# A change to a kernel

A Trainium2 kernel in Tile. Each change is traced through the code before it is run; then its result is given, and at the end why.

## The reference

~~~python
import numpy as np
def setup_inputs():
    m, k, n = 4096, 4096, 4096
    return {
        "a": np.random.randn(m, k).astype(np.float32),
        "b": np.random.randn(k, n).astype(np.float32),
        "bias": np.random.randn(n).astype(np.float32),
    }
def reference(a: np.ndarray, b: np.ndarray, bias: np.ndarray) -> np.ndarray:
    return np.tanh(np.matmul(a, b) + bias)
import numpy as _np_drawn
_drawn = setup_inputs
def setup_inputs():
    _np_drawn.random.seed(43460892)
    return _drawn()
~~~

## The kernel

This version passes the check below.

~~~python
from contextlib import ExitStack
import concourse.bass as bass
import concourse.tile as tile
from concourse import mybir
from concourse._compat import with_exitstack
from concourse.bass import ds
P = 128
QP = 32
NB = 512
NCW = 2 * NB
T = 16
TB = 4
TP = T // 2
fp32 = mybir.dt.float32
fp16 = mybir.dt.float16
ADD = mybir.AluOpType.add
SUB = mybir.AluOpType.subtract
MUL = mybir.AluOpType.mult
TANH = mybir.ActivationFunctionType.Tanh
COPY = mybir.ActivationFunctionType.Copy
PRODUCTS = {
    0: ("m2", "s2", "b11"),
    2: ("m5", "s5", "b22"),
    4: ("m3", "a11", "d3"),
    5: ("m1", "s1", "d1"),
    6: ("m4", "a22", "d4"),
    8: ("m6", "s6", "e6"),
    10: ("m7", "s7", "e7"),
}
SLOTS = 7
QUADS = ("a11", "a12", "a21", "a22")
@with_exitstack
def kernel_body(
    ctx: ExitStack,
    tc: tile.TileContext,
    a: bass.AP,
    b: bass.AP,
    bias: bass.AP,
    out: bass.AP,
):
    nc = tc.nc
    M, K = a.shape
    K2, N = b.shape
    assert (M, K, K2, N) == (4096, 4096, 4096, 4096)
    NC = N // NCW
    NP = M // (2 * P)
    KQ = K // 4
    singles = ctx.enter_context(tc.tile_pool(name="singles", bufs=1))
    bops = ctx.enter_context(tc.tile_pool(name="bops", bufs=1))
    quads = ctx.enter_context(tc.tile_pool(name="quads", bufs=2))
    sums = ctx.enter_context(tc.tile_pool(name="sums", bufs=3))
    wide = ctx.enter_context(tc.tile_pool(name="wide", bufs=8))
    temps = ctx.enter_context(tc.tile_pool(name="temps", bufs=2))
    outs = ctx.enter_context(tc.tile_pool(name="outs", bufs=3))
    psum = ctx.enter_context(tc.tile_pool(name="psum", bufs=1, space=bass.MemoryType.PSUM))
    dram = ctx.enter_context(tc.tile_pool(name="dram", bufs=1, space=bass.MemoryType.DRAM))
    ctx.enter_context(tc.manual_schedule())
    def tt(out_, in0, in1, op):
        nc.vector.tensor_tensor(out=out_, in0=in0, in1=in1, op=op)
    zeros = singles.tile([P, NB], fp16, name="zeros")
    bias_bc = singles.tile([P, NCW], fp32, name="bias_bc")
    scratch = [dram.tile([P, 4, T, P], fp16, name=f"scratch_{i}") for i in range(NP)]
    nc.vector.memset(zeros, 0.0)
    banks = [psum.tile([P, NB], fp32, name=f"ps_{i}", tag=f"ps_{i}") for i in range(8)]
    for ps in banks:
        nc.tensor.matmul(ps, zeros[:, :P], zeros, start=True, stop=True)
    def bank(n, s, what):
        two = items[n][2] is not None
        if what == "z":
            return banks[4 + 2 * (n % 2) + (s if two else 0)]
        return banks[(0 if what == "d" else 2) + (s if two else n % 2)]
    items = []
    for c in range(NC):
        order = list(range(NP)) if c % 2 == 0 else list(range(NP - 1, -1, -1))
        duo = tuple(order[:2])
        items += [(c, duo, 0, c > 0), (c, duo, 1, c > 0)]
        items += [(c, (i,), None, False) for i in order[2:-2]]
        duo = tuple(reversed(order[-2:]))
        if c < NC - 1:
            items += [(c, duo, 0, False), (c, duo, 1, False)]
        else:
            items += [(c, (i,), None, False) for i in order[-2:]]
    per = len(items) // NC
    early = {0, 1, *range(3, NP - 2, 2), NP - 2, NP - 1}
    def again(n):
        return items[n][3]
    def stays(n):
        return n + 2 < len(items) and items[n + 2][3]
    def natural(n):
        c, pairs, part, _ = items[n]
        return not again(n) and (c == 0 or (c == 1 and pairs[0] not in early))
    def kept(n):
        c, pairs, part, _ = items[n]
        return natural(n) and (c == 1 or pairs[0] in early)
    nat, aset = {}, {}
    def load_nat(n, r):
        c, pairs, part, _ = items[n]
        for u in range(2):
            if part is None:
                tl = wide.tile([P, 2, KQ], fp16, name="nat", tag="wide")
                for q in (0, 2, 1, 3):
                    src = a[ds((2 * pairs[0] + r) * P + u * 2 * QP, 2 * QP), ds(q * KQ, KQ)]
                    nc.gpsimd.dma_start(
                        out=tl[ds(q * QP, QP), :, :],
                        in_=src.rearrange("(mb p) k -> p mb k", p=QP),
                    )
            else:
                tl = wide.tile([P, 4, 2, TP * QP], fp16, name="nat", tag="wide")
                for q in (0, 2, 1, 3):
                    for h in range(2):
                        k0 = q * KQ + h * T * QP + part * TP * QP
                        src = a[ds((2 * pairs[u] + r) * P, P), ds(k0, TP * QP)]
                        nc.gpsimd.dma_start(
                            out=tl[ds(q * QP, QP), :, h, :],
                            in_=src.rearrange("(mb p) k -> p mb k", p=QP),
                        )
            nat[n, r, u] = tl
    def quad(n, name):
        if name not in aset[n]:
            aset[n][name] = quads.tile([P, T, P], fp16, name=name, tag=name)
        return aset[n][name]
    def turn(n, name, u):
        c, pairs, part, _ = items[n]
        r, h = int(name[1]) - 1, int(name[2]) - 1
        if part is None:
            src = nat[n, r, u][:, :, ds(h * T * QP, T * QP)]
            dst = quad(n, name)[:, :, ds(u * 2 * QP, 2 * QP)]
        else:
            src = nat[n, r, u][:, :, h, :]
            dst = quad(n, name)[:, ds(u * TP, TP), :]
        nc.vector.transpose(
            dst.rearrange("P t (mb p) -> P mb t p", p=QP),
            src.rearrange("P mb (t x) -> P mb t x", x=QP),
        )
    def stored(n, name):
        c, pairs, part, _ = items[n]
        i = QUADS.index(name)
        if part is None:
            return [(quad(n, name), scratch[pairs[0]][:, i, :, :])]
        return [
            (quad(n, name)[:, ds(s * TP, TP), :], scratch[p][:, i, ds(part * TP, TP), :])
            for s, p in enumerate(pairs)
        ]
    def keep(n, name):
        if kept(n):
            for here, there in stored(n, name):
                nc.sync.dma_start(out=there, in_=here)
    def fetch(n, name):
        for here, there in stored(n, name):
            nc.sync.dma_start(out=here, in_=there)
    def asum(n, name):
        s = aset[n]
        x, y = {
            "s2": ("a21", "a22"), "s5": ("a12", "a11"), "s1": ("a22", "a11"),
            "s6": ("a21", "a11"), "s7": ("a22", "a12"),
        }[name]
        over = {"s6": "a21", "s7": "a12"}.get(name)
        if over is None or stays(n):
            s[name] = sums.tile([P, T, P], fp16, name=name, tag="sum")
        else:
            s[name] = s[over]
        tt(s[name], s[x], s[y], SUB)
    bop, raw = {}, {}
    def new_bop(name, blk):
        bop[name, blk] = bops.tile([P, TB, NB], fp16, name=f"{name}_{blk}", tag=f"{name}_{blk}")
        return bop[name, blk]
    def load_b(dst, c, blk, h, j):
        for q in (0, 2, 1, 3):
            k0 = q * KQ + h * T * QP + blk * TB * QP
            src = b[ds(k0, TB * QP), ds(c * NCW + j * NB, NB)]
            nc.gpsimd.dma_start(
                out=dst[ds(q * QP, QP)], in_=src.rearrange("(t x) n -> x t n", x=QP)
            )
    def load_raw(name, c, blk):
        raw[name, blk] = wide.tile([P, TB, NB], fp16, name=name, tag="wide")
        load_b(raw[name, blk], c, blk, *((0, 1) if name == "b12" else (1, 0)))
    def load_op(name, c, blk):
        load_b(new_bop(name, blk), c, blk, *((0, 0) if name == "b11" else (1, 1)))
    def bsum(name, blk):
        x, y, op = {
            "d3": ("b12", "b22", ADD), "d1": ("b11", "b22", SUB), "d4": ("b11", "b21", ADD),
            "e6": ("b11", "b12", ADD), "e7": ("b21", "b22", ADD),
        }[name]
        x, y = (bop[i, blk] if (i, blk) in bop else raw[i, blk] for i in (x, y))
        tt(new_bop(name, blk), x, y, op)
    def load_bias(c):
        src = bias[ds(c * NCW, NCW)]
        nc.sync.dma_start(
            out=bias_bc, in_=bass.AP(tensor=src.tensor, offset=src.offset, ap=[[0, P], *src.ap])
        )
    state, asides = {}, {}
    def product(n, what, left, right):
        c, pairs, part, _ = items[n]
        for s, pair in enumerate(pairs):
            st = state.setdefault((n, s), {})
            where = {"m2": "z", "m5": "z", "m1": "z", "m7": "z", "m3": "c", "m4": "d", "m6": "v"}[what]
            st[where] = bank(n, s, where)
            ts_ = range(T) if part is None else range(TP)
            for i, t in enumerate(ts_):
                at = aset[n][left][:, t + s * TP, :]
                tb = t if part is None else part * TP + t
                bt = bop[right, tb // TB][:, tb % TB, :]
                nc.tensor.matmul(
                    st[where], at, bt,
                    start=what == "m2" and i == 0, stop=i == len(ts_) - 1,
                    skip_group_check=True,
                )
            after(n, s, what, st)
    def store(o, pair, r, c, j):
        nc.sync.dma_start(
            out=out[ds((2 * pair + r) * P, P), ds(c * NCW + j * NB, NB)], in_=o
        )
    def new_out():
        return outs.tile([P, NB], fp32, name="o", tag="o")
    def result(src, *where):
        o = new_out()
        nc.scalar.activation(o, src, TANH)
        store(o, *where)
    def after(n, s, what, st):
        c, pairs, part, _ = items[n]
        pair = pairs[s]
        first, last = part in (None, 0), part in (None, 1)
        if what == "m2":
            add21 = bias_bc[:, :NB] if first else asides[pair][0]
            add12 = bias_bc[:, NB:] if first else asides[pair][1]
            st["d"] = bank(n, s, "d")
            tt(st["d"], st["z"], add21, ADD)
            st["s"] = temps.tile([P, NB], fp32, name="s", tag="sc")
            tt(st["s"], st["z"], add12, SUB)
        elif what == "m5":
            st["c"] = bank(n, s, "c")
            tt(st["c"], st["z"], st["s"], SUB)
        elif what == "m3":
            if last:
                st["cs"] = temps.tile([P, NB], fp32, name="cs", tag="sc")
                nc.scalar.copy(st["cs"], st["c"])
                if not first:
                    tt(st["cs"], st["cs"], asides[pair][2], ADD)
                result(st["c"], pair, 0, c, 1)
            else:
                asides[pair] = [
                    tl[:, i]
                    for tl in (wide.tile([P, 2, NB], fp32, name="aside", tag="wide") for _ in range(2))
                    for i in range(2)
                ]
                nc.scalar.copy(asides[pair][1], st["c"])
        elif what == "m1":
            if last:
                st["v"] = bank(n, s, "v")
                tt(st["v"], st["cs"], st["z"], SUB)
            else:
                st["v"] = bank(n, s, "v")
                nc.scalar.activation(st["v"], st["z"], COPY, scale=-1.0)
        elif what == "m4":
            if last:
                st["ds"] = temps.tile([P, NB], fp32, name="ds", tag="ds")
                nc.scalar.copy(st["ds"], st["d"])
                if not first:
                    tt(st["ds"], st["ds"], asides[pair][3], ADD)
                result(st["d"], pair, 1, c, 0)
            else:
                nc.scalar.copy(asides[pair][0], st["d"])
        elif what == "m6":
            if last:
                result(st["v"], pair, 1, c, 1)
            else:
                nc.scalar.copy(asides[pair][2], st["v"])
        else:
            if last:
                o = new_out()
                tt(o, st["ds"], st["z"], SUB)
                nc.scalar.activation(o, o, TANH)
                store(o, pair, 0, c, 0)
            else:
                nc.scalar.activation(asides[pair][3], st["z"], COPY, scale=-1.0)
    work = {}
    def at_slot(slot, f, *args):
        work.setdefault(slot, []).append((f, args))
    def prepare(n):
        s0 = SLOTS * (n - 1)
        if again(n):
            at_slot(s0, lambda: aset[n].update((i, aset[n - 2][i]) for i in QUADS))
        elif natural(n):
            at_slot(s0 - 7, load_nat, n, 1)
            at_slot(s0 - 4, load_nat, n, 0)
            for name, at in (("a22", (0, 0)), ("a21", (2, 2)), ("a11", (3, 4)), ("a12", (5, 5))):
                for u in range(2):
                    at_slot(s0 + at[u], turn, n, name, u)
                at_slot(s0 + at[1], keep, n, name)
        else:
            for name, at in (("a22", 0), ("a21", 1), ("a11", 2), ("a12", 4)):
                at_slot(s0 + at, fetch, n, name)
        late = stays(n)
        at_slot(s0 + 4, asum, n, "s2")
        at_slot(s0 + 6, asum, n, "s5")
        at_slot(s0 + 9, asum, n, "s1")
        at_slot(s0 + (12 if late else 8), asum, n, "s6")
        at_slot(s0 + (15 if late else 13), asum, n, "s7")
    def change(c, part, n):
        s0 = SLOTS * n
        blks = (2 * part, 2 * part + 1)
        for i, blk in enumerate(blks):
            at_slot(s0 + 1, load_op, "b11", c, blk)
            at_slot(s0 + 3, load_op, "b22", c, blk)
            at_slot(s0 + (4 if part else -3), load_raw, "b12", c, blk)
            at_slot(s0 + (8 if part else -2), load_raw, "b21", c, blk)
            at_slot(s0 + 8 + i, bsum, "d3", blk)
            at_slot(s0 + 9 + i, bsum, "e6", blk)
            at_slot(s0 + 11 + i, bsum, "d1", blk)
            at_slot(s0 + 12 + i, bsum, "d4", blk)
            at_slot(s0 + 13 + i, bsum, "e7", blk)
    for n in range(len(items)):
        aset[n] = {}
        prepare(n)
    for c in range(NC):
        change(c, 0, per * c - 2)
        change(c, 1, per * c - 1)
        at_slot(SLOTS * (per * c - 1) + 3, load_bias, c)
    for slot in range(min(work), SLOTS * len(items) + 4):
        for f, args in work.get(slot, ()):
            f(*args)
        for pos, p in PRODUCTS.items():
            n, r = divmod(slot - pos, SLOTS)
            if r == 0 and 0 <= n < len(items):
                product(n, *p)
_INS = ['a', 'b', 'bias']
_OUTS = [((4096, 4096), 'float32')]
def kernel(**inputs):
    import numpy as _np
    import concourse.bacc as _bacc
    import concourse.tile as _tile
    from concourse import mybir as _mybir
    from concourse.bass_utils import run_bass_kernel_spmd as _run
    nc = _bacc.Bacc("TRN2", target_bir_lowering=False, num_devices=1)
    arrays, args = {}, []
    for name in _INS:
        a = _np.ascontiguousarray(inputs[name])
        if a.dtype.kind in "iu":
            a = a.astype(_np.int64)
        arrays[f"in_{name}_dram"] = a
        args.append(nc.dram_tensor(f"in_{name}_dram", a.shape, _mybir.dt.from_np(a.dtype), kind="ExternalInput").ap())
    for i, (shape, dtype) in enumerate(_OUTS):
        dt = _mybir.dt.from_np(_np.dtype(dtype))
        args.append(nc.dram_tensor(f"out_{i}_dram", shape, dt, kind="ExternalOutput").ap())
    with _tile.TileContext(nc) as tc:
        kernel_body(tc, *args)
    r = _run(nc, [arrays], core_ids=[0])
    got = tuple(r.results[0][f"out_{i}_dram"] for i in range(len(_OUTS)))
    return got[0]
~~~

## The check

Each version is built for the chip and then run in the instruction-level simulator with its race detector on. The run must end, and the outputs must be finite and agree with the reference within bounds. A version can fail by a data race, a semaphore race, a deadlock, NaN or inf, wrong values, a read of memory that it has not written, or a refusal by the build. The simulator fills memory that was never written with NaN and refuses most reads of bytes that still belong to an earlier tile. Tile gives a tile its slot at its first write; tiles of one tag take their slots in the order in which the code first writes them, while other ready work may be reordered; a deadlock over slots is found when the kernel is built.

## Change 1, to the kernel above

~~~diff
--- before.py
+++ after.py
@@ -11,8 +11,11 @@
 T = 16
 TB = 4
 TP = T // 2
+PLAIN = 3
+WARM = 8
 fp32 = mybir.dt.float32
 fp16 = mybir.dt.float16
+bf16 = mybir.dt.bfloat16
 ADD = mybir.AluOpType.add
 SUB = mybir.AluOpType.subtract
 MUL = mybir.AluOpType.mult
@@ -27,8 +30,12 @@
     8: ("m6", "s6", "e6"),
     10: ("m7", "s7", "e7"),
 }
+FIRST = {0: 0, 2: 6, 4: 2, 5: 4, 6: 5, 8: 8, 10: 10}
 SLOTS = 7
 QUADS = ("a11", "a12", "a21", "a22")
+ORDER = "ABCCBAABCCBAABCCBAABCCBA"
+ROWS = {"A": (0, 1), "B": (2, 3), "C": (4, 5)}
+CTILES = (("e7_2", "e6_2"), ("e7_3", "e6_3"))
 @with_exitstack
 def kernel_body(
     ctx: ExitStack,
@@ -58,12 +65,8 @@
     def tt(out_, in0, in1, op):
         nc.vector.tensor_tensor(out=out_, in0=in0, in1=in1, op=op)
     zeros = singles.tile([P, NB], fp16, name="zeros")
-    bias_bc = singles.tile([P, NCW], fp32, name="bias_bc")
+    ident = singles.tile([P, P], fp16, name="ident")
     scratch = [dram.tile([P, 4, T, P], fp16, name=f"scratch_{i}") for i in range(NP)]
-    nc.vector.memset(zeros, 0.0)
-    banks = [psum.tile([P, NB], fp32, name=f"ps_{i}", tag=f"ps_{i}") for i in range(8)]
-    for ps in banks:
-        nc.tensor.matmul(ps, zeros[:, :P], zeros, start=True, stop=True)
     def bank(n, s, what):
         two = items[n][2] is not None
         if what == "z":
@@ -73,15 +76,15 @@
     for c in range(NC):
         order = list(range(NP)) if c % 2 == 0 else list(range(NP - 1, -1, -1))
         duo = tuple(order[:2])
-        items += [(c, duo, 0, c > 0), (c, duo, 1, c > 0)]
-        items += [(c, (i,), None, False) for i in order[2:-2]]
+        if c > 0:
+            items += [(c, duo, 0, True), (c, duo, 1, True)]
+        items += [(c, (i,), None, False) for i in order[2 if c else PLAIN:-2]]
         duo = tuple(reversed(order[-2:]))
         if c < NC - 1:
             items += [(c, duo, 0, False), (c, duo, 1, False)]
         else:
             items += [(c, (i,), None, False) for i in order[-2:]]
-    per = len(items) // NC
-    early = {0, 1, *range(3, NP - 2, 2), NP - 2, NP - 1}
+    early = {*range(5, NP - 2, 2), NP - 2, NP - 1}
     def again(n):
         return items[n][3]
     def stays(n):
@@ -105,33 +108,40 @@
                         in_=src.rearrange("(mb p) k -> p mb k", p=QP),
                     )
             else:
-                tl = wide.tile([P, 4, 2, TP * QP], fp16, name="nat", tag="wide")
+                tl = wide.tile([P, 4, KQ // 2], fp16, name="nat", tag="wide")
                 for q in (0, 2, 1, 3):
-                    for h in range(2):
-                        k0 = q * KQ + h * T * QP + part * TP * QP
-                        src = a[ds((2 * pairs[u] + r) * P, P), ds(k0, TP * QP)]
-                        nc.gpsimd.dma_start(
-                            out=tl[ds(q * QP, QP), :, h, :],
-                            in_=src.rearrange("(mb p) k -> p mb k", p=QP),
-                        )
+                    src = a[ds((2 * pairs[u] + r) * P, P), ds(q * KQ + part * KQ // 2, KQ // 2)]
+                    nc.gpsimd.dma_start(
+                        out=tl[ds(q * QP, QP), :, :],
+                        in_=src.rearrange("(mb p) k -> p mb k", p=QP),
+                    )
             nat[n, r, u] = tl
     def quad(n, name):
         if name not in aset[n]:
             aset[n][name] = quads.tile([P, T, P], fp16, name=name, tag=name)
         return aset[n][name]
+    def transpose(dst, src, lowest):
+        nb = src.shape[2]
+        split = [(0, nb, "P mb b (t x) -> P mb b t x")]
+        if lowest:
+            split = [(0, 1, "P mb b (x t) -> P mb b t x"), (1, nb - 1, split[0][2])]
+        for b0, n, order in split:
+            if n:
+                nc.vector.transpose(
+                    dst[:, ds(b0 * TB, n * TB), :].rearrange(
+                        "P (b t) (mb p) -> P mb b t p", t=TB, p=QP
+                    ),
+                    src[:, :, ds(b0, n), :].rearrange(order, t=TB),
+                )
     def turn(n, name, u):
         c, pairs, part, _ = items[n]
         r, h = int(name[1]) - 1, int(name[2]) - 1
+        src = nat[n, r, u].rearrange("P mb (b h k) -> P mb b h k", h=2, k=TB * QP)[:, :, :, h, :]
         if part is None:
-            src = nat[n, r, u][:, :, ds(h * T * QP, T * QP)]
             dst = quad(n, name)[:, :, ds(u * 2 * QP, 2 * QP)]
         else:
-            src = nat[n, r, u][:, :, h, :]
             dst = quad(n, name)[:, ds(u * TP, TP), :]
-        nc.vector.transpose(
-            dst.rearrange("P t (mb p) -> P mb t p", p=QP),
-            src.rearrange("P mb (t x) -> P mb t x", x=QP),
-        )
+        transpose(dst, src, h == 0 and not part)
     def stored(n, name):
         c, pairs, part, _ = items[n]
         i = QUADS.index(name)
@@ -161,16 +171,21 @@
             s[name] = s[over]
         tt(s[name], s[x], s[y], SUB)
     bop, raw = {}, {}
+    side = bops.tile([P, TB, NCW], fp16, name="side", tag="side")
     def new_bop(name, blk):
-        bop[name, blk] = bops.tile([P, TB, NB], fp16, name=f"{name}_{blk}", tag=f"{name}_{blk}")
+        if blk == 0 and name in ("b11", "e6"):
+            bop[name, blk] = side[:, :, ds(0 if name == "b11" else NB, NB)]
+        else:
+            bop[name, blk] = bops.tile([P, TB, NB], fp16, name=f"{name}_{blk}", tag=f"{name}_{blk}")
         return bop[name, blk]
     def load_b(dst, c, blk, h, j):
+        off = b.offset + (2 * blk + h) * TB * QP * N + c * NCW + j * NB
+        dx, dt = (1, QP) if h or blk else (TB, 1)
         for q in (0, 2, 1, 3):
-            k0 = q * KQ + h * T * QP + blk * TB * QP
-            src = b[ds(k0, TB * QP), ds(c * NCW + j * NB, NB)]
-            nc.gpsimd.dma_start(
-                out=dst[ds(q * QP, QP)], in_=src.rearrange("(t x) n -> x t n", x=QP)
-            )
+            src = bass.AP(
+                tensor=b.tensor, offset=off + q * KQ * N, ap=[[dx * N, QP], [dt * N, TB], [1, NB]]
+            )
+            nc.gpsimd.dma_start(out=dst[ds(q * QP, QP)], in_=src)
     def load_raw(name, c, blk):
         raw[name, blk] = wide.tile([P, TB, NB], fp16, name=name, tag="wide")
         load_b(raw[name, blk], c, blk, *((0, 1) if name == "b12" else (1, 0)))
@@ -183,12 +198,60 @@
         }[name]
         x, y = (bop[i, blk] if (i, blk) in bop else raw[i, blk] for i in (x, y))
         tt(new_bop(name, blk), x, y, op)
+    bias_bc = singles.tile([P, NCW], fp32, name="bias_bc")
     def load_bias(c):
         src = bias[ds(c * NCW, NCW)]
         nc.sync.dma_start(
             out=bias_bc, in_=bass.AP(tensor=src.tensor, offset=src.offset, ap=[[0, P], *src.ap])
         )
+    def bias_parts():
+        x = bops.tile([2 * QP, 2, NB], fp32, name="x", tag="d1_1")
+        parts = bops.tile([2 * QP, 3, NB], bf16, name="parts", tag="d4_1")
+        pick = bops.tile([2 * QP, 2, P], bf16, name="pick", tag="e6_1")
+        nc.vector.memset(zeros, 0.0)
+        nc.vector.memset(ident, 1.0)
+        nc.vector.memset(x[:, 0], 0.0)
+        for j in range(2):
+            nc.scalar.dma_start(out=x[ds(j * QP, 1), 0], in_=bias[ds(j * NB, NB)].unsqueeze(0))
+        nc.vector.memset(pick, 0.0)
+        for j in range(2):
+            nc.vector.memset(pick[ds(j * QP, 1), j], 1.0)
+        return x, parts, pick
+    def split_bias(i, x, parts, pick):
+        if i == 0:
+            nc.vector.tensor_scalar(
+                out=parts[:, 0], in0=x[:, 0], scalar1=3e38, scalar2=-3e38,
+                op0=mybir.AluOpType.min, op1=mybir.AluOpType.max,
+            )
+            tt(x[:, 1], x[:, 0], parts[:, 0], SUB)
+        else:
+            nc.vector.tensor_copy(parts[:, 1], x[:, 1])
+            tt(parts[:, 2], x[:, 1], parts[:, 1], SUB)
+    def spread_bias(x, parts, pick):
+        for j in range(2):
+            ps = psum.tile([P, NB], fp32, name="spread", tag=f"ps_{1 + j}")
+            for i in range(3):
+                nc.tensor.matmul(ps, pick[:, j], parts[:, i], start=i == 0, stop=i == 2)
+            nc.scalar.copy(bias_bc[:, ds(j * NB, NB)], ps)
     state, asides = {}, {}
+    def last_product(n, left, right):
+        c, (pair,), part, _ = items[n]
+        st = state[n, 0]
+        halves = (
+            (st["v"], ds(0, NB // 2), nc.sync), (st["w"], ds(NB // 2, NB // 2), nc.scalar)
+        )
+        for to, half, queue in halves:
+            for t in range(T):
+                nc.tensor.matmul(
+                    to[:, half], aset[n][left][:, t, :], bop[right, t // TB][:, t % TB, half],
+                    start=False, stop=t == T - 1, skip_group_check=True,
+                )
+            o = new_out()
+            nc.scalar.activation(o[:, half], to[:, half], TANH)
+            queue.dma_start(
+                out=out[ds((2 * pair + 1) * P, P), ds(c * NCW + NB + half.start, NB // 2)],
+                in_=o[:, half],
+            )
     def product(n, what, left, right):
         c, pairs, part, _ = items[n]
         for s, pair in enumerate(pairs):
@@ -247,7 +310,12 @@
         elif what == "m1":
             if last:
                 st["v"] = bank(n, s, "v")
-                tt(st["v"], st["cs"], st["z"], SUB)
+                if n < len(items) - 1:
+                    tt(st["v"], st["cs"], st["z"], SUB)
+                else:
+                    st["w"] = bank(n - 1, s, "z")
+                    for to, half in ((st["v"], ds(0, NB // 2)), (st["w"], ds(NB // 2, NB // 2))):
+                        tt(to[:, half], st["cs"][:, half], st["z"][:, half], SUB)
             else:
                 st["v"] = bank(n, s, "v")
                 nc.scalar.activation(st["v"], st["z"], COPY, scale=-1.0)
@@ -281,21 +349,34 @@
         if again(n):
             at_slot(s0, lambda: aset[n].update((i, aset[n - 2][i]) for i in QUADS))
         elif natural(n):
-            at_slot(s0 - 7, load_nat, n, 1)
-            at_slot(s0 - 4, load_nat, n, 0)
-            for name, at in (("a22", (0, 0)), ("a21", (2, 2)), ("a11", (3, 4)), ("a12", (5, 5))):
+            loads = {0: (-5, -4), 1: (0, 4), 2: (5, 6)}.get(n, (s0 - 7, s0 - 4))
+            for r in range(2):
+                at_slot(loads[1 - r], load_nat, n, r)
+            turns = {
+                0: (("a22", (-2, -1)), ("a21", (-2, -1)), ("a11", (0, 1)), ("a12", (0, 1))),
+                1: (("a22", (3, 3)), ("a21", (4, 5)), ("a11", (7, 7)), ("a12", (8, 8))),
+            }.get(n, [(i, (s0 + x, s0 + y)) for i, (x, y) in {
+                "a22": (0, 0), "a21": (2, 2), "a11": (3, 4), "a12": (5, 5)
+            }.items()])
+            for name, at in turns:
                 for u in range(2):
-                    at_slot(s0 + at[u], turn, n, name, u)
-                at_slot(s0 + at[1], keep, n, name)
+                    at_slot(at[u], turn, n, name, u)
+                if n:
+                    at_slot(at[1], keep, n, name)
         else:
             for name, at in (("a22", 0), ("a21", 1), ("a11", 2), ("a12", 4)):
                 at_slot(s0 + at, fetch, n, name)
         late = stays(n)
-        at_slot(s0 + 4, asum, n, "s2")
-        at_slot(s0 + 6, asum, n, "s5")
-        at_slot(s0 + 9, asum, n, "s1")
-        at_slot(s0 + (12 if late else 8), asum, n, "s6")
-        at_slot(s0 + (15 if late else 13), asum, n, "s7")
+        end_ = n == len(items) - 1
+        sums_at = {"s2": 4, "s5": 6, "s1": 9}
+        sums_at["s6"] = 12 if late else 13 if end_ else 8
+        sums_at["s7"] = 15 if late else 12 if end_ else 13
+        if n == 0:
+            sums_at = {"s2": 6, "s5": 9, "s1": 12, "s6": 11, "s7": 13}
+        elif n == 1:
+            sums_at.update({"s2": 6, "s5": 8, "s6": 10})
+        for name, at in sums_at.items():
+            at_slot(s0 + at, asum, n, name)
     def change(c, part, n):
         s0 = SLOTS * n
         blks = (2 * part, 2 * part + 1)
@@ -304,25 +385,215 @@
             at_slot(s0 + 3, load_op, "b22", c, blk)
             at_slot(s0 + (4 if part else -3), load_raw, "b12", c, blk)
             at_slot(s0 + (8 if part else -2), load_raw, "b21", c, blk)
-            at_slot(s0 + 8 + i, bsum, "d3", blk)
-            at_slot(s0 + 9 + i, bsum, "e6", blk)
-            at_slot(s0 + 11 + i, bsum, "d1", blk)
-            at_slot(s0 + 12 + i, bsum, "d4", blk)
-            at_slot(s0 + 13 + i, bsum, "e7", blk)
+            s1 = s0 + 2 * part + i
+            at_slot(s1 + 8, bsum, "d3", blk)
+            at_slot(s1 + 9, bsum, "e6", blk)
+            at_slot(s1 + 11, bsum, "d1", blk)
+            at_slot(s1 + 12, bsum, "d4", blk)
+            at_slot(s1 + 13, bsum, "e7", blk)
+    mb = {}
+    def opening_b(i, *js):
+        for j in js or (0, 1):
+            name = f"b{i % 2 + 1}{j + 1}"
+            if i % 2 == j:
+                load_op(name, 0, i // 2)
+            else:
+                load_raw(name, 0, i // 2)
+    def right(kt, j):
+        i, t = divmod(kt, TB)
+        name = f"b{i % 2 + 1}{j + 1}"
+        return (bop if i % 2 == j else raw)[name, i // 2][:, t, :]
+    def down(m, j, k0, k1, fresh=False, stop=False):
+        for kt in range(k0, k1):
+            nc.tensor.matmul(
+                mb[m % 4, j], aq[m, kt // T][:, kt % T, :], right(kt, j),
+                start=fresh and kt == k0, stop=stop and kt == k1 - 1, skip_group_check=True,
+            )
+    aq = {}
+    for h in range(2):
+        for m in range(4):
+            aq[m, h] = quads.tile([P, T, P], fp16, name=f"o{QUADS[m]}", tag=QUADS[m])
+        for m in ROWS["C"]:
+            aq[m, h] = bops.tile([P, T, P], fp16, name="ao", tag=CTILES[h][m - 4])
+    rest = [(temps, "sc"), (temps, "ds"), (outs, "o"), (temps, "sc"), (temps, "ds"), (outs, "o"), (outs, "o")]
+    taken = [0]
+    def narrow(name):
+        pool, tag = rest[taken[0] % len(rest)]
+        taken[0] += 1
+        return pool.tile([P, NB], fp32, name=name, tag=tag)
+    spill = {}
+    def put_aside(m, j):
+        spill[m, j] = narrow("spill")
+        nc.scalar.copy(spill[m, j], mb[m % 4, j])
+    def bring_back(m, j):
+        nc.scalar.copy(mb[m % 4, j], spill.pop((m, j)))
+    def add_bias(m, aside):
+        for j in range(2):
+            to = spill[m, j] if aside else mb[m, j]
+            tt(to, to, bias_bc[:, ds(j * NB, NB)], ADD)
+    landed = {}
+    def land(key, m, k0, nk, nrow=2):
+        tl = sums.tile([P, 4 * nrow, nk * QP], fp16, name="land", tag="sum")
+        for q in (0, 2, 1, 3):
+            src = a[ds(m * P, nrow * P), ds(q * KQ + k0 * QP, nk * QP)]
+            nc.gpsimd.dma_start(
+                out=tl[ds(q * QP, QP)], in_=src.rearrange("(mb p) k -> p mb k", p=QP)
+            )
+        landed[key] = (tl, m, k0, nk)
+    def turn_in(key, rows, k0=None, nk=None):
+        tl, m0, l0, ln = landed[key]
+        k0, nk = (l0, ln) if k0 is None else (k0, nk)
+        for m in rows:
+            src = tl[:, ds(4 * (m - m0), 4), ds((k0 - l0) * QP, nk * QP)]
+            transpose(
+                aq[m, k0 // T][:, ds(k0 % T, nk), :],
+                src.rearrange("P mb (b k) -> P mb b k", k=TB * QP), k0 == 0,
+            )
+    bias_tiles = bias_parts()
+    def fill(n, w):
+        ps = psum.tile([P, NB], fp32, name="warm", tag="ps_0")
+        for i in range(n):
+            nc.tensor.matmul(
+                ps[:, ds(0, w)], zeros[:, :P], zeros[:, :w], start=i == 0, stop=i == n - 1
+            )
+    fill(WARM, NB)
+    first = sums.tile([P, 4, 4, TB * QP], fp16, name="first", tag="sum")
+    coarse = bops.tile([P, 4, TB * QP], fp32, name="coarse", tag="d3_1")
+    for m in range(4):
+        src = a[ds(m * P, P), :].rearrange("p (q k) -> p q k", q=4)[:, :, ds(0, TB * QP)]
+        if m == 0:
+            nc.sync.dma_start(out=coarse, in_=src)
+        else:
+            nc.gpsimd.dma_start(out=first[:, m], in_=src)
+        if m == 1:
+            nc.gpsimd.affine_select(
+                out=ident, in_=ident, compare_op=mybir.AluOpType.is_equal, fill=0.0,
+                base=0, pattern=[[-1, P]], channel_multiplier=1,
+            )
+    new_bop("b11", 0)
+    raw["b12", 0] = side[:, :, ds(NB, NB)]
+    for t in range(0, TB, 2):
+        for q in (0, 2, 1, 3):
+            src = bass.AP(
+                tensor=b.tensor, offset=b.offset + (q * KQ + t) * N,
+                ap=[[TB * N, QP], [N, 2], [1, NCW]],
+            )
+            nc.gpsimd.dma_start(out=side[ds(q * QP, QP), ds(t, 2), :], in_=src)
+    land("C0", 4, 0, TP)
+    opening_b(1)
+    land("B1", 2, TB, TP)
+    def turn_first(m, copy):
+        if m == 0:
+            copy(first[:, m], coarse)
+            split_bias(0, *bias_tiles)
+        tp = psum.tile([P, TB, P], fp16, name="tp", tag=f"ps_{4 + m}")
+        for t in range(TB):
+            nc.tensor.transpose(tp[:, t, :], first[:, m, :].rearrange("P q (x t) -> P t (q x)", t=TB)[:, t], ident)
+        for t in range(0, TB, 2):
+            copy(aq[m, 0][:, ds(t, 2), :], tp[:, ds(t, 2), :])
+    turn_first(0, nc.vector.tensor_copy)
+    fill(3, NB)
+    turn_first(1, nc.scalar.copy)
+    fill(3, NB)
+    split_bias(1, *bias_tiles)
+    turn_first(2, nc.vector.tensor_copy)
+    fill(2, NB)
+    turn_first(3, nc.scalar.copy)
+    fill(2, NB)
+    spread_bias(*bias_tiles)
+    fill(4, NB)
+    land("A1", 0, TB, TP)
+    opening_b(2)
+    for m in range(4):
+        for j in range(2):
+            mb[m, j] = psum.tile([P, NB], fp32, name=f"ps_{2 * m + j}", tag=f"ps_{2 * m + j}")
+    banks = [mb[i] for i in ((3, 0), (0, 0), (2, 1), (1, 0), (2, 0), (0, 1), (3, 1), (1, 1))]
+    def end(m, j):
+        o = narrow("o")
+        nc.scalar.activation(o, mb[m % 4, j], TANH)
+        store(o, m // 2, m % 2, 0, j)
+    def visit(v):
+        g = ORDER[v]
+        i = ORDER[:v].count(g)
+        rows = ROWS[g]
+        across = [(m, j) for j in range(2) for m in rows]
+        if v == 0:
+            for m in range(4):
+                for j in range(2):
+                    down(m, j, 0, 2, True)
+        if i == 0 and g in "AB":
+            for m, j in across:
+                down(m, j, 2, TB, stop=True)
+                if g == "A":
+                    put_aside(m, j)
+            return
+        leaves = g != "B" and g != ORDER[v + 1]
+        for m, j in across if v > 4 else [(m, j) for m in rows for j in range(2)]:
+            down(m, j, TB * i, TB * (i + 1), i == 0, leaves or i == 7)
+            if i == 7:
+                end(m, j)
+            elif leaves:
+                put_aside(m, j)
+            other = m + 4 if g == "A" else m - 4
+            if leaves and (other, j) in spill:
+                bring_back(other, j)
+    def last_visit(j):
+        for m in ROWS["A"]:
+            down(m, j, 7 * TB, 8 * TB, stop=True)
+            end(m, j)
+    for slot, f, *args in (
+        (-22, turn_in, "C0", (4, 5)),
+        (-21, add_bias, 2, False), (-21, add_bias, 3, False),
+        (-20, add_bias, 0, True), (-20, add_bias, 1, True),
+        (-20, land, "C2", 4, TP, TP), (-20, opening_b, 3),
+        (-19, turn_in, "B1", (2, 3), TB, TB), (-19, turn_in, "B1", (2, 3), TP, TB),
+        (-18, turn_in, "A1", (0, 1), TB, TB), (-18, turn_in, "A1", (0, 1), TP, TB),
+        (-17, land, "B3", 2, 3 * TB, TP), (-17, land, "A3", 0, 3 * TB, TP), (-17, opening_b, 4),
+        (-17, add_bias, 4, True), (-17, add_bias, 5, True), (-17, bsum, "d4", 0),
+        (-16, turn_in, "C2", (4, 5)),
+        (-15, land, "C4", 4, T, TP), (-15, opening_b, 5),
+        (-15, bsum, "d3", 0), (-15, bsum, "e6", 0), (-14, bsum, "d1", 0), (-14, bsum, "e7", 0),
+        (-13, turn_in, "B3", (2, 3), 3 * TB, TB), (-13, turn_in, "B3", (2, 3), T, TB),
+        (-13, turn_in, "A3", (0, 1), 3 * TB, TB), (-13, turn_in, "A3", (0, 1), T, TB),
+        (-12, land, "B5", 2, 5 * TB, TP), (-12, land, "A5", 0, 5 * TB, TP), (-12, opening_b, 6),
+        (-12, bsum, "d4", 1), (-12, bsum, "d3", 1), (-11, bsum, "e6", 1), (-11, bsum, "d1", 1),
+        (-10, turn_in, "C4", (4, 5)), (-10, bsum, "e7", 1),
+        (-9, land, "C6", 4, 6 * TB, TP), (-9, opening_b, 7),
+        (-9, bsum, "d4", 2), (-8, bsum, "d3", 2), (-8, bsum, "e6", 2),
+        (-7, turn_in, "B5", (2, 3)), (-7, turn_in, "A5", (0, 1)),
+        (-6, land, "AB7", 0, 7 * TB, TB, 4),
+        (-6, bsum, "d1", 2), (-6, bsum, "e7", 2),
+        (-4, turn_in, "C6", (4, 5)),
+        (-3, bsum, "d4", 3), (-2, turn_in, "AB7", (2, 3)), (0, turn_in, "AB7", (0, 1)),
+        (2, bsum, "d3", 3), (3, bsum, "d1", 3), (4, bsum, "e6", 3), (4, bsum, "e7", 3),
+    ):
+        at_slot(slot, f, *args)
     for n in range(len(items)):
         aset[n] = {}
         prepare(n)
-    for c in range(NC):
-        change(c, 0, per * c - 2)
-        change(c, 1, per * c - 1)
-        at_slot(SLOTS * (per * c - 1) + 3, load_bias, c)
-    for slot in range(min(work), SLOTS * len(items) + 4):
+    for c in range(1, NC):
+        n = next(n for n in range(len(items)) if items[n][0] == c)
+        change(c, 0, n - 2)
+        change(c, 1, n - 1)
+        at_slot(SLOTS * (n - 1) + 3, load_bias, c)
+    for slot in range(1 - len(ORDER), SLOTS * len(items) + 4):
         for f, args in work.get(slot, ()):
             f(*args)
+        if slot < 0:
+            visit(slot + len(ORDER) - 1)
+        elif slot in (1, 5):
+            last_visit(slot // 4)
+        if slot in FIRST:
+            product(0, *PRODUCTS[FIRST[slot]])
         for pos, p in PRODUCTS.items():
             n, r = divmod(slot - pos, SLOTS)
-            if r == 0 and 0 <= n < len(items):
-                product(n, *p)
+            if r == 0 and 0 < n < len(items):
+                if n < len(items) - 1 or p[0] not in ("m6", "m7"):
+                    product(n, *p)
+                elif p[0] == "m6":
+                    product(n, *PRODUCTS[10])
+                else:
+                    last_product(n, *PRODUCTS[8][1:])
 _INS = ['a', 'b', 'bias']
 _OUTS = [((4096, 4096), 'float32')]
 def kernel(**inputs):
~~~

### Trace

1. The hunks in order.
- Constants: `FIRST`, `ORDER`, `ROWS`, `CTILES`, bf16.
- `ident` is added. The eight zero matmuls that primed the banks go.
- `items`: chunk 0 now starts at pair 3 (`PLAIN`), and pairs 0-2 (rows 0-5) get a plain opening.
- `load_nat`, `transpose`, `turn`: K is split into blocks of 128 that alternate between h=0 and h=1, and block 0 has a permuted order.
- `side` holds b11_0 and e6_0. `load_b` has hand-made APs.
- Bias goes through three bf16 parts. `last_product` is added.
- `prepare` and `change` get new slots.
- Opening code: `mb`, `aq`, `spill`, `land`, `visit`, and a table of slots from -22 to 4.

2. Is K ordered alike on both sides? `turn` views a quarter as `(b h k)` with k=128, so tile (h, b) starts at (2b+h)*128. `load_b` uses `(2 * blk + h) * TB * QP * N`, which agrees. Block 0 takes `(x t)`, k=4x+t. `load_b` uses strides (TB, 1) only when h=0 and blk=0, and the side DMA has `[[TB*N,QP],[N,2],...]` offset by t. The PE route picks `P t (q x)`, the same map. With part=1, `not part` is false, so its blocks 2 and 3 stay plain. Consistent.

3. Opening visits: slot -23 is v=0, slot -1 is v=22, and v=23 runs through `last_visit` at slots 1 and 5. A stands at v 0,5,6,11,12,17,18,23; B at 1,4,7,...,22; C at 2,3,8,9,14,15,20,21. Each has eight visits, i=0..7, so 32 tiles of K per row.

4. Are the A operands ready? C0 is turned at -22 and used at -21. B1 is turned at -19, used at -19 (v4) and -16. A1 is turned at -18, used at -18 and -17. C2 is turned at -16, used at -15. A3 is turned at -13, used at -12 and -11. C4 is turned at -10, used at -9. A5/B5 are turned at -7, used from -7. C6 is turned at -4, used at -3. AB7 is turned at -2 for B (v22 at -1) and at 0 for A (slot 1). Work precedes visit in a slot, so each is written first.

5. Written-bits without the priming block: does any start=False matmul meet clear bits? v0 starts all eight mb banks at full width (`down(m, j, 0, 2, True)`). C starts again at v2 on mb[0..1]. `bring_back` is a ScalarE write, and the Trainium skill's PSUM page says such writes leave the bits alone, so they remain set by C's matmuls and A accumulates onto the restored sums. The 2-byte transposes use ps_4..ps_7 before the mb tiles, whose first matmul has start=True. Strassen's c, d, v banks inherit set bits. Closed.

6. Bank reuse at the hand-over: item 0 has z=banks[4]=mb(2,0), d=banks[0]=mb(3,0), c=v=banks[2]=mb(2,1), all B's, ended at slot -1. Item 1 starts at slot 7 with mb(3,1), mb(0,0), mb(1,0), ended by slot 1. mb(0,1) and mb(1,1) end at 5. These are the same tiles, so accesses are tracked.

7. `sum`, three slots: first, C0, B1, A1, C2, B3, A3, C4, B5, A5, C6, AB7, s2, s5, s1. A1 needs first, finished by `turn_first`. C2 (-20) needs C0 (-22). B3 (-17) needs B1 (-19). A3 needs A1 (-18). C4 (-15) needs C2 (-16). B5/A5 (-12) need -13. C6 (-9) needs -10. AB7 (-6) needs -7. Item 0's sums lie at s0=-7, so s2=-1, s5=2, s6=4, s1=5, s7=6. s5 needs C6 (-4) and s1 needs AB7 (0). No cycle.

8. Does item 0's late s7 block item 2's quads? Item 2 turns a22 at slot 7; `"s7": 13` is relative to s0=-7 and falls at 6, s1 at 5, m4 at 2. a21 (s6 in place) is read by m6 at 8 and overwritten at 9; a12 by m7 at 10, overwritten at 12. Item 1's a11 at 7 needs aq[0,1], last read by `last_visit(1)` at 5; a22 at 3 needs v22. The order holds.

9. `wide`, eight slots: raws b21_0, b12_1, b21_1, b12_2, b21_2, b12_3, b21_3 take seven. Item 0's four loads (-5, -4) need one free slot and the first three raws, whose last sums are at -14, -11, -10. Item 1's at 0 need b12_2 (-8) and b21_2 (-6, with v17 at -6). At 4 they need two more free slots, and item 0's r=1 tiles are last read by the turns at -2 and -1. The slot-5 visit reads b22_3, a bop, not b21_3. Closed.

10. `spill` over sc, ds, o (2, 2, 3). v0 takes sc, ds, o, sc. v3 is m-major: ds, o, o, then sc, whose first holder (0,0) was restored three steps earlier. v6 takes ds, o, sc, ds; v9 o, o, sc, ds; v12 o, sc, ds, o; v15 o, sc, ds, o; v18 sc, ds, o, o. Each finds its predecessor released by an earlier `bring_back`. `add_bias` on A's spills at -20 precedes v3's pop; on C's at -17 it precedes v6's.

11. `bops` tags: coarse in d3_1 ends before -12; x, parts, pick end before -11. C's tiles e7_2/e6_2 are last read by v9 (-14), rewritten at -6/-8; e7_3/e6_3 last by v21 (-2), rewritten at 4. b12_0 in `side` is summed in place by e6_0 at -15, after d3_0 and after v2 (-21). For c≥1, b11_0 is reloaded after its m2 and e6_0 after m6.

12. Later `change`: part 1 sums move two slots later. For n=13, s0=84: e7_2/e7_3 come at 99/100; item 16's r=0 loads stand at 101. It fits.

13. Space in bytes: bops 28×4096=114688, quads 32768, sums 12288, wide 32768, temps 8192, outs 6144, singles 1024+256+4096=5376. Total 212224. 224-16 KiB leaves about 212,800. Fits by about 600.

14. Bias: x is memset, then rows 0 and 32 are loaded. The hi, mid and low bf16 parts are matmuls with K=64 on legal start partitions, summed in fp32. parts[:,2] is written before `spread_bias`. Identity: `affine_select` on SBUF, legal for GpSimd. Transposes are fp16 to fp16 with unit-step even output, so pairs land aligned.

15. Item 0 order m2, m4, m5, m3, m1, m6, m7: d is complete after m4, z gains M5 then M1, v=cs-z. The algebra is unchanged. d3_3 (2), d1_3 (3), e6_3/e7_3 (4) precede 5, 6, 8, 10.

16. Last item: m7 at pos 8 (s7 at 7n+5), m6 at pos 10 (s6 at 7n+6). w is item n-1's z bank, read at 7n+3, rewritten at 7n+5. Bits are set, and only written halves of o are stored.

17. Scratch: early is {5,7,9,11,13,14,15}; c=1 keeps 0-4, 6, 8, 10, 12. All sixteen pairs are stored before c=2 fetches.

18. Nothing found fails. The riskiest access is the restored PSUM partial sums under start=False, closed by the full-width `start=fresh` matmuls. Tight slot margins (steps 9, 10, 13) leave some doubt. The forecast is a pass.

Verdict before the run: it passes the check (chance of passing: 85 in 100).

### Result

The version passed the check. It also gave the right result on a Trainium2 chip.

## Why change 1 passed

A near version deadlocked:

~~~text
DeadlockException: Deadlock detected!
Tile a22_1127 (needed by I-1128, InstStreamTranspose from kernel.py::130) is waiting for a slot of tag 'a22' (without tag= or offset=, a tile's tag is its name) of pool 'quads' (bufs=2); all of that tag's slots are held by a22_1006, a22_856.
Tile nat_1214 (needed by I-1215, InstDMACopy from kernel.py::106) is waiting for a slot of tag 'wide' of pool 'wide' (bufs=8); all of that tag's slots are held by nat_1013, nat_1018, nat_1047, nat_1052, nat_1095, nat_1100, nat_1131, nat_1136.
If the tiles on a line above must be live at the same time, raise bufs= for their tag or give some of them another tag.
  line 616, in kernel: with _tile.TileContext(nc) as tc:
~~~

From that version to this one:

~~~diff
--- before.py
+++ after.py
@@ -373,5 +373,5 @@
         sums_at["s7"] = 15 if late else 12 if end_ else 13
         if n == 0:
-            sums_at = {"s2": 6, "s5": 9, "s1": 12, "s6": 13, "s7": 16}
+            sums_at = {"s2": 6, "s5": 9, "s1": 12, "s6": 11, "s7": 13}
         elif n == 1:
             sums_at.update({"s2": 6, "s5": 8, "s6": 10})
~~~

The tight place is `quads`, with `bufs=2` per tag. Item 2 has s0=7, so its first a22 transpose comes at slot 7. The two a22 tiles before it belong to items 0 and 1, so item 0 must have finished with its a22 by then.

Item 0's s0 is -7. The line `sums_at = {"s2": 6, "s5": 9, "s1": 12, "s6": 11, "s7": 13}` puts s1 at slot 5 and s7 at slot 6. s7 is the last VectorE read of that a22, one slot before the transpose.

The near version has `"s6": 13, "s7": 16`, which are slots 6 and 9. Its s7 is written behind item 2's transpose on the same engine, yet must run before that transpose can get a slot. The message names the waiting side of this, though not s7: a22_1127, needed by `InstStreamTranspose`, waits on a22_1006 and a22_856, likely items 1 and 0.

The nat_1214 line follows: VectorE is stopped before item 1's a12 turns at slot 8, so nat tiles stay held.

The deciding rule is that a slot is given at first write and freed only after all readers. The check states the first half; the message, with both slots still held, bears out the second. The near version got no program; the passing one was right on the chip.

The trace in hindsight. The forecast was right. Step 8 decided it: it places s7 at slot 6 (-7+13) and s1 at 5, against item 2's a22 turn at 7, which is the margin the near version loses. Step 18 ranked the restored PSUM sums as riskiest, whereas the run shows the slot order of step 8 to be the place that breaks. The pass settles the slot doubts of steps 9 and 10 and the about 600 spare bytes of step 13, as the build found slots and space for everything. No step rested on left-out lines.

To carry over. When sums or loads of a software pipeline under `tc.manual_schedule()` are moved to other slots, check for each tag that the last reader of the tile whose slot is reused is written before the new tile's first write, above all where both run on VectorE.
